# A change to a kernel

A Trainium2 kernel in raw Bass. Each change is traced through the code before it is run; then its result is given, and at the end why.

## The inputs

From the reference program:

~~~python
D_MODEL = 1024
BATCH = 1
SEQ = 256
DEPTH = 1
GRID_W = 64
CTX_LEN = 256
NORM_EPS = 1e-6
ROPE_BASE = 10000.0
MASK_VALUE = -1e30
DA_HEADS = 4
DA_HEAD_DIM = 64
Q_BLOCK = 128
WA_HEADS = 8
WA_KV_HEADS = 2
WA_GROUP = WA_HEADS // WA_KV_HEADS
WA_HEAD_DIM = 64
WINDOW = 128
BAND_BLOCK = WINDOW
QA_COLS = DA_HEADS * 2 * DA_HEAD_DIM
KA_COLS = DA_HEADS * 2 * DA_HEAD_DIM
VA_COLS = DA_HEADS * 2 * DA_HEAD_DIM
QB_COLS = WA_HEADS * WA_HEAD_DIM
KB_COLS = WA_KV_HEADS * WA_HEAD_DIM
VB_COLS = WA_KV_HEADS * WA_HEAD_DIM
IN_COLS = QA_COLS + KA_COLS + VA_COLS + QB_COLS + KB_COLS + VB_COLS
SPLIT_POINTS = [QA_COLS, QA_COLS + KA_COLS, QA_COLS + KA_COLS + VA_COLS,
                QA_COLS + KA_COLS + VA_COLS + QB_COLS,
                QA_COLS + KA_COLS + VA_COLS + QB_COLS + KB_COLS]
DA_OUT = DA_HEADS * 2 * DA_HEAD_DIM
WA_OUT = WA_HEADS * WA_HEAD_DIM
MIX_WIDTH = DA_OUT + WA_OUT
N_EXPERTS = 32
TOP_K = 4
D_EXPERT = 1024
SWIGLU_LIMIT = 7.0
MOBA_HEADS = 8
def setup_inputs(seed=0):
    out = dict(first_inputs(seed))
    for name, value in second_inputs(seed + 1).items():
        if name != "x":
            out[name + "_2"] = value
    return out
def setup_inputs(seed=0):
    import zlib
    import numpy as np
    out = dict(_drawn_inputs(seed))
    spreads = {}
    factors = {'norm1_g': 2.961,
     'lam_k1': 8.0,
     'lam_q2': 8.0,
     'sink': 64.0,
     'b_router': 3.815,
     'b_gate_up': 8.0,
     'b_down': 22.104,
     'norm_mem_2': 3.091,
     'ffn_conv_b_2': 3.446,
     'subln_g': 3.0,
     'swa_sinks_2': 4.478}
    for name, (base, spread) in spreads.items():
        noise = np.random.default_rng([zlib.crc32(name.encode()), seed]).standard_normal(out[name].shape)
        drawn = base * np.exp(spread * noise) if base else spread * noise
        out[name] = __import__('jax').numpy.asarray(drawn.astype(out[name].dtype))
    for name, factor in factors.items():
        out[name] = (out[name] * factor).astype(out[name].dtype)
    return out
~~~

## The kernel

This version passes the check below. Parts that the changes do not touch are left out, as marked.

~~~python
from contextlib import ExitStack
import numpy as np
import concourse.bass as bass
from concourse import mybir
F32 = mybir.dt.float32
I32 = mybir.dt.int32
U32 = mybir.dt.uint32
ALU = mybir.AluOpType
ACT = mybir.ActivationFunctionType
AX = mybir.AxisListType
P = 128
D = 1024
KC = D // P
T = 256
TT = T // P
GRID_W = 64
EPS = 1e-6
# ... lines 18 to 32 left out
RING = 6
# ... lines 34 to 46 left out
AT_HX = 2048
AT_YT = 6144
# ... lines 49 to 67 stand in the diff
def build(nc, io, out):
    ctx = ExitStack()
    with ctx:
        def sb(name, shape, dt=F32):
            return ctx.enter_context(nc.sbuf_tensor(name, shape, dt))
        def sem(name):
            return ctx.enter_context(nc.semaphore(name))
        ring = sb("ring", [P, RING, SLOT])
        small = sb("small", [P, SMALL_N])
        arena = sb("arena", [P, ARENA])
# ... lines 78 to 88 left out
        tot = sb("tot", [P, 2])
        rsum = sb("rsum", [P, 2, 2])
        fneg = sb("fneg", [P, 1])
        oss = sb("oss", [P, 4])
        nrm = sb("nrm", [P, 2, T])
# ... lines 94 to 105 left out
        ps = ctx.enter_context(nc.psum_tensor("ps", [P, 8, 512], F32))
        bias_rows = nc.dram_tensor("bias_rows", [16, 512], F32)
        def col(name):
            at, width = SMALL_AT[name]
            return small[:, at:at + width]
        def buf(at, *shape):
            n = 1
            for s in shape:
                n *= s
            v = arena[:, at:at + n]
            if len(shape) == 2:
                return v.rearrange("p (a b) -> p a b", a=shape[0])
            if len(shape) == 3:
                return v.rearrange("p (a b c) -> p a b c", a=shape[0], b=shape[1])
            return v
        def slot(u, a):
            return ring[:, u % RING, :].rearrange("p (a n) -> p a n", a=a)
# ... lines 123 to 125 left out
        hx = buf(AT_HX, KC, 2 * T)
        yT = buf(AT_YT, KC, T)
        qa, ka = buf(AT_QA, 4, T), buf(AT_KA, 4, 2 * T)
        qb, kb = buf(AT_QB, 4, T), buf(AT_KB, 2, 2 * T)
        va, vb = buf(AT_VA, 4, 512), buf(AT_VB, 4, P)
# ... lines 131 to 137 stand in the diff
        lamw = buf(AT_LAM, 2, HD)
        pick = arena[:, AT_PICK:AT_PICK + TT * TOP_K * N_EXPERTS].rearrange("p (a b c) -> p a b c", a=TT, b=TOP_K)
        gates_t = arena[0:N_EXPERTS, AT_GT:AT_GT + T]
        hx2, hx2tm = buf(AT_HX2, KC, T), buf(AT_HX2TM, TT, D)
        xg, sgt, s_hot = buf(AT_XG, KC, 2 * SLOTS), buf(AT_SGT, T), buf(AT_S, TT, 2, SLOTS)
        sg_hot, esel = buf(AT_SG, TT, 2 * SLOTS), buf(AT_SEL, SLOTS)
        memT, bias = buf(AT_MEM, KC, T), buf(AT_BIAS, 8, 384)
# ... lines 145 to 150 stand in the diff
        q_sw, k_sw, v_sw = buf(AT_QSW, 4, T), buf(AT_KSW, 2, T), buf(AT_VSW, TT, P)
        q_me = buf(AT_QME, 4, T)
        s_c, e_c, p_c = buf(AT_S2, 2, 2, T), buf(AT_E2, 2, 2, T), buf(AT_P2, 2, 2, T)
        pT_c = [buf(AT_PT2 + 512 * b, 2, 2, P) for b in range(2)]
        oT = [buf(AT_OMB, 4, T), buf(AT_OSW, 4, T), buf(AT_OME, 4, T)]
# ... lines 156 to 162 left out
        slot_full = [sem(f"slot_full{i}") for i in range(RING)]
        ada_mm, moe_units, more_units = sem("ada_mm"), sem("moe_units"), sem("more_units")
        mem_in, bgu_in, bdn_in = sem("mem_in"), sem("bgu_in"), sem("bdn_in")
        bias_out, bias_in, sw_bias_in = sem("bias_out"), sem("bias_in"), sem("sw_bias_in")
# ... lines 167 to 169 left out
        brow_mm, brow_set = sem("brow_mm"), sem("brow_set")
        sq_set, sq_used = sem("sq_set"), sem("sq_used")
        ms_set, root_set = sem("ms_set"), sem("root_set")
        lam_set, lame_set, subln_set = sem("lam_set"), sem("lame_set"), sem("subln_set")
        ada_row, ada_t, ada_col = sem("ada_row"), sem("ada_t"), sem("ada_col")
# ... lines 175 to 181 stand in the diff
        out_mm, x1_set = sem("out_mm"), sem("x1_set")
        hx2_pre, hx2_set = sem("hx2_pre"), sem("hx2_set")
# ... lines 184 to 186 left out
        rank_mm, rank_set, most_set = sem("rank_mm"), sem("rank_set"), sem("most_set")
# ... lines 188 to 193 stand in the diff
        mix_mm, mix_set, x3_set, h2_set = sem("mix_mm"), sem("mix_set"), sem("x3_set"), sem("h2_set")
# ... lines 195 to 212 left out
        def blocks(w, c0, width):
            return w.rearrange("(k p) n -> p k n", p=P)[:, :, c0:c0 + width]
# ... lines 215 to 217 left out
        w_in2, w_kv, w_out2 = io["w_in_2"][0], io["w_mem_kv_2"][0], io["w_out_2"][0]
        w_up, w_down2 = io["w_ffn_up_2"][0], io["w_ffn_down_2"][0]
        w_gu, w_dn = io["w_gate_up"][0], io["w_down"][0]
        first = [blocks(w_mod, 512 * u, 512) for u in range(4)]
        U_IN = len(first)
        first += [blocks(w_in, 512 * u, 512) for u in range(4)] + [blocks(w_in, 2048, 256)]
        U_MOD2 = len(first)
# ... lines 225 to 235 stand in the diff
        V_OUT = U_C + len(second)
        second += [blocks(w_out2, 512 * u, 512) for u in range(2)]
        V_UP = U_C + len(second)
        second += [blocks(w_up, 512 * u, 512) for u in range(FC // 2)]
        V_DN = U_C + len(second)
# ... lines 241 to 246 left out
        def filled(u):
            return 16 * (u // RING + 1)
# ... lines 249 to 255 left out
        N_DA, N_AT = 8, 16
        def step_a(a):
            return (a // 4, a % 4) if a < N_DA else ((a - N_DA) % 2, (a - N_DA) // 2)
        def p_upto(a):
            return a + 1 if a < N_DA else N_DA + 2 * (a - N_DA + 1)
# ... lines 261 to 268 left out
        def turn(kind, a, c=0):
            return TURNS.index((kind, a, c))
# ... lines 271 to 286 stand in the diff
                count[0] += 1
                ins.then_inc(done, 1)
                engine.wait_ge(done, count[0])
            return link
        block = ctx.enter_context(nc.Block())
# ... lines 292 to 299 stand in the diff
        def _(sp):
            def load(u, dst, src):
                if u >= RING:
                    sp.wait_ge(*freed[u - RING])
                sp.dma_start(dst, src).then_inc(slot_full[u % RING], 16)
            gu_rows = w_gu.rearrange("e (k p) n -> e p k n", p=P)
            dn_rows = w_dn.rearrange("e (k p) n -> e p k n", p=P)
            def expert_unit(e, q):
                if q < 4:
                    return slot(U_MOE + q, 2), gu_rows[e, :, 2 * q:2 * q + 2, :]
# ... lines 310 to 315 stand in the diff
                load(U_MOE + q, *expert_unit(0, q))
            with sp.Fori(1, N_EXPERTS) as e:
                for q in range(UNITS_EXPERT):
                    sp.wait_ge(moe_units, e * UNITS_EXPERT + (q + 1 - RING))
                    sp.dma_start(*expert_unit(e, q)).then_inc(slot_full[(U_MOE + q) % RING], 16)
            sp.wait_ge(most_set, 1)
            count = sp.value_load(most_i[0:1, 0:1], min_val=0, max_val=T)
            with sp.If(count > SLOTS):
                sp.wait_ge(moe_units, UNITS_EXPERT * N_EXPERTS)
                with sp.Fori(0, ROUNDS_MORE) as r:
                    with sp.Fori(0, N_EXPERTS) as e:
                        sp.wait_ge(more_units, r * (UNITS_EXPERT * N_EXPERTS) + e * UNITS_EXPERT + 1)
                        for q in range(UNITS_EXPERT):
                            sp.dma_start(*expert_unit(e, q)).then_inc(more_full[(U_MOE + q) % RING], 16)
# ... lines 330 to 332 left out
            for k in range(KC):
                sp.wait_ge(o_set, k + 1)
                sp.dma_start(out[:, k, :], xT[:, k, :]).then_inc(o_out, 16)
            sp.wait_ge(o_out, 16 * KC)
# ... lines 337 to 344 left out
        @block.gpsimd
# ... lines 346 to 358 stand in the diff
            bias_loads(pool, 1, sw_bias_in)
        @block.tensor
        def _(pe):
            def mm(out_, lhsT, rhs, start, stop, **kw):
                return nc.tensor.matmul(out_, lhsT, rhs, start=start, stop=stop, **kw)
# ... lines 364 to 367 left out
            def sum_squares(norm, src, bank, width):
                for k in range(KC):
                    pe.wait_ge(sq_set, KC * norm + k + 1)
                    mm(ps[:, bank, 0:width], ones[:], src[:, k % 2, :], k == 0, k == KC - 1).then_inc(sq_used, 1)
# ... lines 372 to 374 left out
            def ada_rows(n, bank):
                u = n if n < 4 else U_MOD2 + n - 4
                w = slot(u, KC)
                pe.wait_ge(slot_full[u % RING], filled(u))
# ... lines 379 to 385 left out
            def ada_turn(n, bank):
# ... lines 387 to 389 left out
                nc.tensor.transpose(ps[:, bank, 0:P], modrow[:, n % 2, :], ident).then_inc(ada_t, 1)
            pe.wait_ge(cs_set, 1)
# ... lines 392 to 397 stand in the diff
                    pe.wait_ge(proj_dve, upto(ROPED, n - 2))
                    if upto(COPIED, n - 2):
                        pe.wait_ge(proj_act, upto(COPIED, n - 2))
                bank = n % 2
                u = U_IN + {"qa": 0, "ka": 1, "va": 2, "qb": 3, "kb": 4, "vb": 4}[name]
                pe.wait_ge(slot_full[u % RING], filled(u))
# ... lines 404 to 437 left out
            def scores(a):
                qt, j = step_a(a)
                b = a % 2
                if a == 0:
# ... lines 442 to 447 stand in the diff
                if a >= 2:
                    pe.wait_ge(exp_set, 2 * (a - 1))
                for c in range(2):
                    half = slice(HD * c, HD * c + HD)
                    q = (qa if a < N_DA else qb)[half, j, P * qt:P * qt + P]
                    k = ka[half, j, :] if a < N_DA else kb[half, j // 2, :]
                    last = mm(ps[:, 4 + 2 * b + c, :], q, k, True, True)
                last.then_inc(sc_mm, 1)
            def turn_bank(kind, a, c=0):
# ... lines 457 to 463 stand in the diff
                    pe.wait_ge(p_set, p_upto(a) if a < N_DA else p_upto(a - 1) + c + 1)
                for kt in range(4):
                    last = nc.tensor.transpose(ps[:, 2, P * kt:P * kt + P], src[:, P * kt:P * kt + P], ident)
                last.then_inc(pt_mm, 1)
            def values(a):
                qt, j = step_a(a)
                pe.wait_ge(pt_set, turn("p", a, int(a >= N_DA)) + 1)
# ... lines 471 to 487 left out
            for a in range(N_AT + 2):
# ... lines 489 to 505 left out
                if N_DA < a <= N_AT:
# ... lines 507 to 512 stand in the diff
            for n in range(4):
                u = U_OUT + n // 2
                w = slot(u, KC)
                pe.wait_ge(slot_full[u % RING], filled(u))
                if n >= 2:
                    pe.wait_ge(x1_set, 2 * (n - 1))
                for c in range(2):
                    m = 2 * (n % 2) + c
                    for k in range(KC):
                        last = mm(ps[:, n % 2, T * c:T * c + T], w[:, k, P * m:P * m + P], yT[:, k, :],
# ... lines 523 to 528 stand in the diff
                        pe.wait_ge(hx2_set, k + 1)
                    last = mm(ps[:, 3, 32 * t:32 * t + 32], hx2[:, k, P * t:P * t + P],
                              col("w_router")[:, 32 * k:32 * k + 32], k == 0, k == KC - 1)
                last.then_inc(log_mm, 1)
            pe.wait_ge(x1_set, KC)
            for n in range(4):
# ... lines 535 to 537 left out
                for c in range(4):
# ... lines 539 to 544 stand in the diff
                if t:
                    mm(ps[:, 4, 32 * t:32 * t + 32], ones[:], chosen[:, 0, :], False, True)
            for t in range(TT):
                last = mm(ps[:, 4, 64:96], ones[:], chosen[:, t, :], t == 0, t == TT - 1)
            last.then_inc(rank_mm, 1)
# ... lines 550 to 564 stand in the diff
            def round_pe(S, r):
# ... lines 566 to 645 left out
            with if_more(pe):
# ... lines 647 to 653 stand in the diff
                u, c0 = C_UNIT[name] if name != "gate" else (V_IN + 6 + i // 2, 0)
                m0 = 2 * (i % 2)
                w = ring[:, u % RING, 0:2048].rearrange("p (k n) -> p k n", k=KC) if u == V_IN + 4 else slot(u, KC)
# ... lines 657 to 667 stand in the diff
                                last = mm(ps[HD * half:HD * half + HD, n % 2, T * c:T * c + T],
                                          w[:, k, HD * c:HD * c + HD], src[:, k, :], k == 0, k == KC - 1)
# ... lines 670 to 690 stand in the diff
                b = a % 2
                if a % 8 == 0:
                    pe.wait_ge(c_act, (C_EARLY, C_EARLY + 4, C_EARLY + 6)[kind])
# ... lines 694 to 706 left out
            def turn_c(a):
                kind, j, qt, keys, heads = step_c(a)
# ... lines 709 to 717 left out
            def values_c(a):
                kind, j, qt, keys, heads = step_c(a)
# ... lines 720 to 806 left out
        def _(act):
# ... lines 808 to 819 left out
            def square(norm, k, dst, src):
                if k >= 2:
                    act.wait_ge(sq_used, KC * norm + k - 1)
                A(dst, src, ACT.Square).then_inc(sq_set, 1)
            def root(norm):
                act.wait_ge(ms_set, norm + 1)
                A(nrm[:, 1], nrm[:, 0], ACT.Sqrt).then_inc(root_set, 1)
            act.wait_ge(x_in, 16)
            act.wait_ge(ctx_in, 16)
            for k in range(KC):
                if k >= 2:
                    act.wait_ge(sq_used, k - 1)
                A(sq[:, k % 2, 0:T], xT[:, k], ACT.Square)
                A(sq[:, k % 2, T:2 * T], hx[:, k, T:2 * T], ACT.Square).then_inc(sq_set, 1)
            act.wait_ge(ms_set, 1)
            A(rope1, shuf, ACT.Sqrt).then_inc(root_set, 1)
            def ada_copy(n, bank):
                act.wait_ge(ada_mm, n + 1)
                if n >= 2:
                    act.wait_ge(ada_t, n - 1)
# ... lines 840 to 845 stand in the diff
                  scale=scale1[:, k, 1:2]).then_inc(hx_c, 1)
            def copy_job(n):
# ... lines 848 to 851 left out
                if name in ("ka", "kb"):
                    dst = ka if name == "ka" else kb
                    act.wait_ge(proj_dve, upto(ROPED, n))
                    A(dst[:, i, T:2 * T], ps[:, n % 2, T:2 * T], ACT.Copy).then_inc(proj_act, 1)
                elif name == "va":
                    A(va[:, i], ps[:, n % 2, :], ACT.Copy).then_inc(proj_act, 1)
                else:
                    A(vb, ps[:, n % 2, :].rearrange("p (a b) -> p a b", a=4), ACT.Copy).then_inc(proj_act, 1)
            for n in range(EARLY):
                copy_job(n)
            act.wait_ge(subln_set, 1)
            def copy_turn(kind, s, c=0):
                act.wait_ge(pt_mm, turn(kind, s, c) + 1)
                src = ps[:, 2, :].rearrange("p (a b) -> p a b", a=4)
                if kind == "y":
                    A(yT[:, 0:4, P * s:P * s + P], src, ACT.Copy, scale=subln_s[:, 0:1]).then_inc(pt_set, 1)
                else:
                    if s >= 2:
                        act.wait_ge(pv_mm, s - 1)
                    A(pT_a[s % 2][:, c], src, ACT.Copy).then_inc(pt_set, 1)
            for a in range(N_AT + 2):
                if a < N_AT:
# ... lines 874 to 880 stand in the diff
                    if a >= N_DA:
                        for c in range(2):
                            A(esink[:, b, c:c + 1], col("sink")[:, 2 * j + c:2 * j + c + 1], ACT.Exp,
                              bias=negm[:, b, c:c + 1]).then_inc(sinkexp_set, 1)
# ... lines 885 to 893 left out
                if a - 2 in (3, 7):
                    act.wait_ge(pv_mm, a - 1)
                    if a - 2 == 7:
                        act.wait_ge(pt_mm, turn("y", 0) + 1)
                    A(y_da, ps[:, 3, :], ACT.Copy).then_inc(ov_set, 1)
                    act.wait_ge(ov_set, (a - 2) // 4 + 1)
                    A(o_sq, y_da, ACT.Square).then_inc(osq_set, 1)
                if a - 2 >= N_DA:
                    qt, j = step_a(a - 2)
                    act.wait_ge(pv_mm, a - 1)
                    A(yT[:, 4 + j, P * qt:P * qt + P], ps[:, 3, 0:P], ACT.Copy).then_inc(pv_set, 1)
                if N_DA < a <= N_AT:
                    copy_turn("p", a - 1, 1)
# ... lines 907 to 913 stand in the diff
            for k in range(KC):
# ... lines 915 to 920 stand in the diff
            act.wait_ge(bgu_zero, 1)
            act.dma_start(b_gu[0:N_EXPERTS], io["b_gate_up"][0]).then_inc(bgu_in, 16)
            for n in range(4):
                act.wait_ge(tm_mm, n + 1)
                A(hx2tm[:, n // 2, 512 * (n % 2):512 * (n % 2) + 512], ps[:, n % 2, :], ACT.Copy).then_inc(tm_set, 1)
            act.wait_ge(top_set, 1)
# ... lines 927 to 938 stand in the diff
                def copy_gather(half, n):
                    act.wait_ge(S.gather_mm, n)
                    A(xg[:, 4 * half:4 * half + 4, :], ps[:, 2, :].rearrange("p (a b) -> p a b", a=4),
                      ACT.Copy).then_inc(S.x_ready, 1)
                for half in range(2):
                    copy_gather(half, r * 34 + (half + 1))
                with act.Fori(0, N_EXPERTS // 2) as i:
                    for j in range(2):
# ... lines 947 to 950 left out
                        A(sgt, ps[:, 3, 0:T], ACT.Copy).then_inc(S.sgt_ready, 1)
# ... lines 952 to 964 left out
            def copy_c(n):
                name, i = C_JOBS[n]
                act.wait_ge(c_mm, n + 1)
                src = ps[:, n % 2, :]
                pair = src.rearrange("p (a b) -> p a b", a=2)
                if name == "gate":
                    A(gate[i // 4][:, 2 * (i % 4):2 * (i % 4) + 2], pair, ACT.Sigmoid).then_inc(c_act, 1)
                    return
# ... lines 973 to 995 stand in the diff
                if a < N_C:
                    kind, j, qt, keys, heads = step_c(a)
# ... lines 998 to 1001 left out
                    for c in range(heads):
                        src = s_c[:, b, c, 0:keys] if kind < 2 else ps[:, 4 + 2 * b, 0:keys]
                        A(e_c[:, b, c, 0:keys], src, ACT.Exp, bias=negm[:, b, c:c + 1],
                          scale=MEM_SCALE if kind == 2 else 1.0, accum_out=esum[:, b, c:c + 1]).then_inc(c_exp, 1)
# ... lines 1006 to 1011 left out
                if 1 <= a <= N_C:
                    s = a - 1
                    kind, j, qt, keys, heads = step_c(s)
# ... lines 1015 to 1021 left out
                if a >= 2:
                    kind, j, qt, keys, heads = step_c(a - 2)
# ... lines 1024 to 1056 left out
        def _(dve):
# ... lines 1058 to 1066 left out
            V.tensor_tensor(cs[:, :, 0:2], cvec, csig[:].rearrange("p (k v) -> p k v", v=2),
                            ALU.mult).then_inc(cs_set, 1)
            V.tensor_scalar(subln_s[:], col("subln"), 1.0 - LAM_INIT, None, ALU.mult).then_inc(subln_set, 1)
# ... lines 1070 to 1073 left out
            dve.wait_ge(sq_used, KC)
            V.tensor_scalar(shuf, ps[:, 7, :], 1.0 / D, EPS, ALU.mult, ALU.add).then_inc(ms_set, 1)
            dve.wait_ge(root_set, 1)
            link(V.reciprocal(r1, rope1))
            for k in range(KC):
# ... lines 1079 to 1084 stand in the diff
                b_mod = col("b_mod")[:, 4 * n:4 * n + 4].unsqueeze(2).to_broadcast([P, 4, 2])
# ... lines 1086 to 1091 stand in the diff
                                   ALU.mult).then_inc(scaled1, 1)
            dve.wait_ge(scaled1, 1)
            for k in range(KC):
                V.tensor_scalar(hx[:, k, 0:T], hx[:, k, 0:T], scale1[:, k, 0:1], modcol[:, k, 0:1], ALU.mult,
                                ALU.add).then_inc(hx_x, 1)
            swap16 = [(i + 16) % 32 for i in range(32)]
            def rope(n):
# ... lines 1099 to 1102 left out
                if name in ("qa", "qb"):
                    w, dst = 2 * T, (qa if name == "qa" else qb)[:, 2 * i:2 * i + 2]
                else:
                    w, dst = T, (ka if name == "ka" else kb)[:, i:i + 1, 0:T]
# ... lines 1107 to 1119 left out
            def maxima(a):
# ... lines 1121 to 1129 left out
                if a < N_DA:
                    V.tensor_scalar(negm[:, b], mx[:, b], -QK_SCALE, None, ALU.mult).then_inc(max_set, 1)
                else:
                    link(V.scalar_tensor_tensor(mx[:, b], mx[:, b], QK_SCALE, col("sink")[:, 2 * j:2 * j + 2], ALU.mult,
                                                ALU.max))
                    V.tensor_scalar(negm[:, b], mx[:, b], -1.0, None, ALU.mult).then_inc(max_set, 1)
            def normalise(s):
                b = s % 2
                dve.wait_ge(exp_set, 2 * (s + 1))
# ... lines 1139 to 1155 stand in the diff
                    maxima(a)
                if a >= 1:
                    normalise(a - 1)
# ... lines 1159 to 1165 left out
                if a in (5, 9):
                    dve.wait_ge(osq_set, a // 4)
                    link(V.tensor_reduce(oss[:], heads(o_sq), AX.X, ALU.add))
                    V.tensor_scalar(oss[:], oss[:], 1.0 / P, EPS, ALU.mult, ALU.add).then_inc(oms_set, 1)
                if a in (6, 10):
                    dve.wait_ge(oroot_set, a // 5)
                    link(V.reciprocal(oss[:], oss[:]))
                    V.tensor_tensor(heads(y_da), heads(y_da), oss[:].unsqueeze(2).to_broadcast([P, 4, P]),
                                    ALU.mult).then_inc(yda_set, 1)
            dve.wait_ge(ada_col, 12)
            link(V.scalar_tensor_tensor(scale2[:], modcol[:, 32:40, 0], 1.0, col("norm2_g"), ALU.add, ALU.mult))
            for m in range(KC):
# ... lines 1178 to 1191 stand in the diff
            dve.wait_ge(log_mm, TT)
            V.tensor_tensor(logits[:], ps[:, 3, 0:64].rearrange("p (a b) -> p a b", a=TT),
                            col("b_router").unsqueeze(1).to_broadcast([P, TT, N_EXPERTS]), ALU.add).then_inc(log_set, 1)
# ... lines 1195 to 1198 left out
            V.tensor_scalar(top_n[:], top_v[:, :, 0], -1.0, None, ALU.mult).then_inc(top_set, 1)
# ... lines 1200 to 1229 left out
            def round_dve(S, r, first):
# ... lines 1231 to 1253 left out
                with dve.Fori(0, N_EXPERTS // 2) as i:
                    for j in range(2):
# ... lines 1256 to 1268 left out
                        V.scalar_tensor_tensor(u_e, lin_e, 1.0, g_e, ALU.add, ALU.mult).then_inc(S.u_ready, 1)
                        dve.wait_ge(S.sig_ready, r * 32 + (e + 1))
                        dve.wait_ge(S.u_ready, r * 32 + (e + 1))
                        V.tensor_tensor(a_e, u_e, sig_e, ALU.mult).then_inc(S.a_ready, 1)
                        dve.wait_ge(S.sgt_mm, r * 32 + (e + 1))
                        gated(e + 1)
                dve.wait_ge(S.gather_mm, r * 34 + 34)
# ... lines 1276 to 1284 stand in the diff
            round_dve(MAIN, 0, before_experts)
# ... lines 1286 to 1289 left out
            for m in range(KC):
                V.scalar_tensor_tensor(xT[:, m], ps[:, 4 + m // 2, T * (m % 2):T * (m % 2) + T], modcol[:, 40 + m, 0:1],
                                       xT[:, m], ALU.mult, ALU.add).then_inc(x2_pre, 1)
            inverse_rms(NORM_FINAL, 2)
            for k in range(KC):
                times(xT[:, k], xT[:, k], col("final_g")[:, k:k + 1]).then_inc(x2_set, 1)
# ... lines 1296 to 1298 left out
            def maxima_c(a):
                kind, j, qt, keys, heads = step_c(a)
# ... lines 1301 to 1317 left out
            def normalise_c(s):
                kind, j, qt, keys, heads = step_c(s)
# ... lines 1320 to 1423 left out
def kernel(**inputs):
# ... lines 1425 to 1429 left out
    for name, src in (("b_mod", "b_mod"), ("norm1_g", "norm1_g"), ("norm2_g", "norm2_g"), ("final_g", "final_g"),
                      ("mix_pre", "norm_mix_pre_2"), ("mix_post", "norm_mix_post_2"), ("ffn_pre", "norm_ffn_pre_2"),
                      ("ffn_post", "norm_ffn_post_2"), ("mem_g", "norm_mem_2"), ("subln", "subln_g"),
                      ("conv_w", "ffn_conv_w_2"), ("conv_b", "ffn_conv_b_2")):
# ... lines 1434 to 1437 left out
    for name, src in (("sink", "sink"), ("swa_sink", "swa_sinks_2"), ("b_router", "b_router")):
# ... lines 1439 to 1449 left out
    io = {}
    feeds = {}
    for n, a in arrays.items():
        a = np.ascontiguousarray(a)
        feeds["in_" + n] = a
        io[n] = nc.dram_tensor("in_" + n, a.shape, mybir.dt.from_np(a.dtype), kind="ExternalInput").ap()
# ... lines 1456 to 1459 left out
~~~

## The check

Each version is built for the chip and then run in the instruction-level simulator with its race detector on. The run must end, and the outputs must be finite and agree with the reference within bounds. A version can fail by a data race, a semaphore race, a deadlock, NaN or inf, wrong values, a read of memory that it has not written, or a refusal by the build. The simulator fills memory that was never written with NaN and refuses most reads of bytes that still belong to an earlier tile.

## Change 1, to the kernel above

~~~diff
--- before.py
+++ after.py
@@ -49,19 +49,19 @@
 AT_QA, AT_KA, AT_QB, AT_KB, AT_VA, AT_VB = 8192, 9216, 11264, 12288, 13312, 15360
 AT_CS, AT_ROW = 15872, 16128
 AT_SQ, AT_R, AT_SH, AT_T1 = 16384, 17408, 17920, 18432
-AT_E, AT_P, AT_PT = 18944, 20992, 23040
-AT_BUCKET, AT_BROW = 18944, 20992
+AT_E, AT_MEM, AT_PT = 18944, 20992, 23040
+AT_BUCKET, AT_BROW = 18944, 23552
 AT_HX2, AT_HX2TM = 2048, 4096
 AT_XG, AT_SGT, AT_S, AT_SG, AT_SEL = 6144, 7168, 7424, 7680, 7936
-AT_MEM, AT_BIAS, AT_BGU, AT_BDN = 8192, 10240, 13312, 15360
+AT_KME, AT_VME, AT_BIAS, AT_BGU, AT_BDN = 8192, 9216, 10240, 13312, 15360
 AT_G, AT_LIN, AT_SIGM, AT_U, AT_A, AT_AT, AT_Y = 16384, 16896, 17408, 17920, 18432, 18944, 19456
 AT_PICK, AT_GT, AT_LAM = 19968, 20224, 23040
-AT_SQ2 = 20992
-AT_H, AT_KME, AT_VME, AT_QMB, AT_KMB = 2048, 4096, 5120, 6144, 7168
+AT_SQ2 = 24320
+AT_H, AT_QMB, AT_KMB = 2048, 6144, 7168
 AT_VMB, AT_VSW, AT_KSW, AT_QSW, AT_QME = 13312, 14336, 14592, 15104, 16128
 AT_S2, AT_E2, AT_P2, AT_PT2, AT_OMB = 17152, 18176, 19200, 20224, 21248
 AT_OSW, AT_OME = 6144, 7168
-AT_GMB, AT_GSW, AT_GME = 8192, 22272, 10240
+AT_GMB, AT_GSW, AT_GME = 4096, 22272, 10240
 AT_MERGED, AT_MIX, AT_SQ3 = 13312, 15360, 17408
 AT_FT, AT_UB, AT_GELU, AT_SQ4 = 4096, 9728, 11776, 12288
 ARENA = 25088
@@ -131,7 +131,7 @@
         cs, modrow = buf(AT_CS, KC, 32), buf(AT_ROW, 2, P)
         sq, r1 = buf(AT_SQ, 2, 512), buf(AT_R, 512)
         shuf, rope1 = buf(AT_SH, 512), buf(AT_T1, 512)
-        e_a, p_a = buf(AT_E, 2, 2, 512), buf(AT_P, 2, 2, 512)
+        e_a = buf(AT_E, 2, 2, 512)
         pT_a = [buf(AT_PT + 1024 * b, 2, 4, P) for b in range(2)]
         o_sq, y_da = buf(AT_SQ, 512), buf(AT_SQ + 512, 512)
         buckets, brow = buf(AT_BUCKET, 1040), buf(AT_BROW, 2, 512)
@@ -145,6 +145,7 @@
         b_gu, b_dn = buf(AT_BGU, 2 * D_EXPERT), buf(AT_BDN, D)
         g_e, lin_e, sig_e, u_e, a_e = (buf(x, 512) for x in (AT_G, AT_LIN, AT_SIGM, AT_U, AT_A))
         aT_e, y_e = buf(AT_AT, 4, P), buf(AT_Y, 512)
+        sq_m = buf(AT_PT + 1024, 2, T)
         sq2, sq3, sq4 = buf(AT_SQ2, 2, T), buf(AT_SQ3, 2, T), buf(AT_SQ4, 2, T)
         h, k_me, v_me = buf(AT_H, KC, T), buf(AT_KME, 4, T), buf(AT_VME, TT, 512)
         q_mb, k_mb, v_mb = buf(AT_QMB, 4, T), buf(AT_KMB, 4, T), buf(AT_VMB, TT, 512)
@@ -175,7 +176,7 @@
         hx_x, hx_c, xr_set, scaled1 = sem("hx_x"), sem("hx_c"), sem("xr_set"), sem("scaled1")
         proj_mm, proj_dve, proj_act = sem("proj_mm"), sem("proj_dve"), sem("proj_act")
         sc_mm, max_set, exp_set, p_set = sem("sc_mm"), sem("max_set"), sem("exp_set"), sem("p_set")
-        sinkexp_set, rsum_set = sem("sinkexp_set"), sem("rsum_set")
+        sinkexp_set = sem("sinkexp_set")
         pt_mm, pt_set, pv_mm, pv_set = sem("pt_mm"), sem("pt_set"), sem("pv_mm"), sem("pv_set")
         ov_set, osq_set, oms_set, oroot_set, yda_set = (sem("ov_set"), sem("osq_set"), sem("oms_set"),
                                                         sem("oroot_set"), sem("yda_set"))
@@ -188,6 +189,7 @@
         gt_mm, gt_set, mem_set = sem("gt_mm"), sem("gt_set"), sem("mem_set")
         x2_pre, x2_set, h_set = sem("x2_pre"), sem("x2_set"), sem("h_set")
         c_mm, c_act = sem("c_mm"), sem("c_act")
+        kv_mm, kv_act = sem("kv_mm"), sem("kv_act")
         c_sc, c_max, c_exp, c_sink, c_p = sem("c_sc"), sem("c_max"), sem("c_exp"), sem("c_sink"), sem("c_p")
         c_pt, c_pts, c_pv, c_pvs = sem("c_pt"), sem("c_pts"), sem("c_pv"), sem("c_pvs")
         br_mm, br_used, mg_set = sem("br_mm"), sem("br_used"), sem("mg_set")
@@ -225,11 +227,12 @@
         first += [blocks(w_mod, 512 * u, 512) for u in range(4, 12)]
         U_OUT = len(first)
         first += [blocks(w_out, 512 * u, 512) for u in range(2)]
+        U_KV = len(first)
+        first += [blocks(w_kv, 512 * u, 512) for u in range(2)]
         U_MOE = len(first)
         U_C = U_MOE + UNITS_EXPERT * N_EXPERTS
-        second = [blocks(w_kv, 512 * u, 512) for u in range(2)]
-        V_IN = U_C + len(second)
-        second += [blocks(w_in2, 512 * u, 512) for u in range(4)] + [blocks(w_in2, 2048, 256)]
+        V_IN = U_C
+        second = [blocks(w_in2, 512 * u, 512) for u in range(4)] + [blocks(w_in2, 2048, 256)]
         second += [blocks(w_in2, 2304 + 512 * u, 512) for u in range(7)]
         V_BR = U_C + len(second)
         second += [rows(io[n][0], 0, 4) for n in ("w_branch_moba_2", "w_branch_swa_2", "w_branch_mem_2")]
@@ -271,16 +274,16 @@
         ADA_STEP = 5
         def ada_at(a):
             return 4 + a - ADA_STEP if ADA_STEP <= a < ADA_STEP + 8 else None
-        C_JOBS = ([("kme", 0), ("kme", 1), ("vme", 0), ("vme", 1), ("qmb", 0), ("qmb", 1), ("kmb", 0), ("kmb", 1),
+        C_JOBS = ([("qmb", 0), ("qmb", 1), ("kmb", 0), ("kmb", 1),
                    ("vmb", 0), ("vmb", 1), ("qsw", 0), ("qsw", 1), ("ksw", 0), ("vsw", 0), ("qme", 0), ("qme", 1)]
                   + [("gate", i) for i in range(12)])
-        C_EARLY, N_C = 10, 24
+        C_EARLY, N_C = 6, 24
         def c_filler(a):
             return C_EARLY + a if a < 14 else (C_EARLY + a - 2 if 16 <= a < 20 else None)
         def step_c(a):
             kind, j, qt = a // 8, a % 8 // 2, a % 2
             return kind, j, qt, (T if kind == 2 else P * (qt + 1)), (1 if kind == 2 else 2)
-        NORM1, NORM2, NORM_MEM, NORM_FINAL, NORM_PRE, NORM_POST, NORM_FFN, NORM_LAST = range(8)
+        NORM1, NORM_MEM, NORM2, NORM_FINAL, NORM_PRE, NORM_POST, NORM_FFN, NORM_LAST = range(8)
         def chain(engine, done):
             count = [0]
             def link(ins):
@@ -292,8 +295,9 @@
         freed = [(ada_mm, n + 1) for n in range(4)]
         freed += [(proj_mm, 2), (proj_mm, 6), (proj_mm, 10), (proj_mm, 12), (proj_mm, 15)]
         freed += [(ada_mm, n + 1) for n in range(4, 12)] + [(out_mm, 2), (out_mm, 4)]
+        freed += [(kv_mm, 2), (kv_mm, 4)]
         freed += [(moe_units, n + 1) for n in range(UNITS_EXPERT * N_EXPERTS)]
-        freed += [(c_mm, 2 * n + 2) for n in range(14)]
+        freed += [(c_mm, 2 * n + 2) for n in range(12)]
         freed += [(br_mm, 4 * n + 4) for n in range(3)] + [(mix_mm, 2), (mix_mm, 4)]
         freed += [(up_mm, 2 * n + 2) for n in range(FC // 2)] + [(dn_mm, n + 1) for n in range((FC + 3) // 4)]
         @block.sync
@@ -310,6 +314,7 @@
                 return slot(U_MOE + q, 4), dn_rows[e, :, 4 * (q - 4):4 * (q - 4) + 4, :]
             sp.dma_start(xT, io["xT"]).then_inc(x_in, 16)
             sp.dma_start(hx[:, :, T:2 * T], io["ctxT"]).then_inc(ctx_in, 16)
+            sp.dma_start(memT, io["memT"]).then_inc(mem_in, 16)
             for u, src in enumerate(first):
                 load(u, unit_dst(u, src), src)
             for q in range(UNITS_EXPERT):
@@ -346,13 +351,6 @@
         def _(pool):
             nc.gpsimd.memset(ones[:], 1.0).then_inc(ones_set, 1)
             nc.gpsimd.memset(cs, 0.0).then_inc(cs_zero, 1)
-            for a in range(N_DA, N_AT):
-                b = a % 2
-                pool.wait_ge(rsum_set, a - N_DA + 1)
-                pool.wait_ge(pt_mm, turn("p", a - 2, int(a - 2 >= N_DA)) + 1)
-                for c in range(2):
-                    nc.gpsimd.tensor_scalar(p_a[:, b, c], e_a[:, b, c], rsum[:, b, c:c + 1], 1.0,
-                                            ALU.mult, ALU.mult).then_inc(p_set, 1)
             pool.wait_ge(pv_mm, N_AT)
             nc.gpsimd.memset(b_gu, 0.0).then_inc(bgu_zero, 1)
             pool.wait_ge(c_max, 8)
@@ -392,6 +390,9 @@
             for n in range(4):
                 ada_rows(n, 5)
                 ada_turn(n, 6)
+                if n == 0:
+                    pe.wait_ge(ms_set, NORM1 + 1)
+                    sum_squares(NORM_MEM, sq_m, 7, T)
             def project(n):
                 name, i = JOBS[n]
                 if n >= 2:
@@ -442,6 +443,7 @@
                     pe.wait_ge(proj_dve, upto(ROPED, EARLY - 1))
                     pe.wait_ge(proj_act, upto(COPIED, EARLY - 1))
                     pe.wait_ge(ada_col, 4)
+                    pe.wait_ge(ms_set, NORM_MEM + 1)
                 if a == N_DA:
                     pe.wait_ge(proj_dve, len(ROPED))
                     pe.wait_ge(proj_act, len(COPIED))
@@ -457,7 +459,7 @@
                 n = turn(kind, a, c)
                 if n:
                     pe.wait_ge(pt_set, n)
-                src = y_da if kind == "y" else p_a[:, a % 2, c]
+                src = y_da if kind == "y" else e_a[:, a % 2, c]
                 if kind == "y":
                     pe.wait_ge(yda_set, a + 1)
                 else:
@@ -507,6 +509,25 @@
                     turn_bank("p", a - 1, 1)
                 if a in (7, 11):
                     turn_bank("y", a // 8)
+            def memory_job(n):
+                u, i, bank = U_KV + n // 2, n % 2, 6 + n % 2
+                w = slot(u, KC)
+                if n == 0:
+                    pe.wait_ge(exp_set, 2 * N_AT)
+                    pe.wait_ge(mem_set, KC)
+                if n >= 2:
+                    pe.wait_ge(kv_act, n - 1)
+                pe.wait_ge(slot_full[u % RING], filled(u))
+                if n < 2:
+                    for c in range(2):
+                        m = 2 * i + c
+                        for k in range(KC):
+                            last = mm(ps[:, bank, T * c:T * c + T], w[:, k, P * m:P * m + P], memT[:, k, :],
+                                      k == 0, k == KC - 1)
+                else:
+                    for k in range(KC):
+                        last = mm(ps[:, bank, :], memT[:, k, P * i:P * i + P], w[:, k, :], k == 0, k == KC - 1)
+                last.then_inc(kv_mm, 1)
             pe.wait_ge(ada_col, 12)
             pe.wait_ge(pt_set, len(TURNS))
             pe.wait_ge(pv_set, N_AT - N_DA)
@@ -523,6 +544,7 @@
                                   k == 0, k == KC - 1)
                 last.then_inc(out_mm, 1)
             sum_squares(NORM2, sq2, 2, T)
+            memory_job(0)
             for t in range(TT):
                 for k in range(KC):
                     if t == 0:
@@ -539,6 +561,7 @@
                     last = nc.tensor.transpose(ps[:, n % 2, P * c:P * c + P], hx2[:, 4 * half + c, P * t:P * t + P],
                                                ident)
                 last.then_inc(tm_mm, 1)
+            memory_job(1)
             pe.wait_ge(route_set, 1)
             for t in range(TT):
                 mm(ps[:, 4, 32 * t:32 * t + 32], col("tri"), chosen[:, t, :], True, t == 0)
@@ -550,15 +573,16 @@
             for t in range(TT):
                 last = nc.tensor.transpose(ps[0:32, 5, P * t:P * t + P], gates[:, t, 0:N_EXPERTS], ident)
             last.then_inc(gt_mm, 1)
+            memory_job(2)
+            memory_job(3)
             pe.wait_ge(gt_set, 1)
             pe.wait_ge(bdn_in, 16)
             pe.wait_ge(most_set, 1)
+            pe.wait_ge(kv_act, 4)
             for m in range(KC):
                 mm(ps[:, 4 + m // 2, T * (m % 2):T * (m % 2) + T], b_dn[0:N_EXPERTS, P * m:P * m + P], gates_t[:],
                    m % 2 == 0, False, skip_group_check=True)
             pe.wait_ge(ms_set, NORM2 + 1)
-            sum_squares(NORM_MEM, sq2, 2, T)
-            pe.wait_ge(ms_set, NORM_MEM + 1)
             pe.wait_ge(tm_set, 4)
             pe.wait_ge(log_set, 1)
             pe.wait_ge(bgu_in, 16)
@@ -647,7 +671,7 @@
                 pe.sem_inc(more_units, 1)
                 with pe.Fori(0, ROUNDS_MORE) as r:
                     round_pe(MORE, r)
-            C_UNIT = {"kme": (U_C, 0), "vme": (U_C + 1, 0), "qmb": (V_IN, 0), "kmb": (V_IN + 1, 0), "vmb": (V_IN + 2, 0),
+            C_UNIT = {"qmb": (V_IN, 0), "kmb": (V_IN + 1, 0), "vmb": (V_IN + 2, 0),
                       "qsw": (V_IN + 3, 0), "ksw": (V_IN + 4, 0), "vsw": (V_IN + 4, P), "qme": (V_IN + 5, 0)}
             def project_c(n):
                 name, i = C_JOBS[n]
@@ -657,11 +681,11 @@
                 pe.wait_ge(slot_full[u % RING], filled(u))
                 if n >= 2:
                     pe.wait_ge(c_act, n - 1)
-                src = memT if name in ("kme", "vme") else h
+                src = h
                 for c in range(2):
                     o = ps[:, n % 2, T * c:T * c + T]
                     for k in range(KC):
-                        if n == 4 and c == 0:
+                        if n == 0 and c == 0:
                             pe.wait_ge(h_set, k + 1)
                         if name == "ksw":
                             for half in range(2):
@@ -670,21 +694,16 @@
                         elif name == "vsw":
                             last = mm(ps[:, n % 2, P * c:P * c + P], src[:, k, P * c:P * c + P], w[:, k, P:2 * P],
                                       k == 0, k == KC - 1)
-                        elif name in ("vme", "vmb"):
+                        elif name == "vmb":
                             if c == 0:
                                 last = mm(ps[:, n % 2, :], src[:, k, P * i:P * i + P], w[:, k, :], k == 0, k == KC - 1)
                         else:
                             last = mm(o, w[:, k, P * (m0 + c):P * (m0 + c) + P], src[:, k, :], k == 0, k == KC - 1)
                 last.then_inc(c_mm, 1)
-            pe.wait_ge(mem_set, KC)
-            project_c(0)
-            project_c(1)
             sum_squares(NORM_FINAL, sq2, 2, T)
-            project_c(2)
             pe.wait_ge(ms_set, NORM_FINAL + 1)
             sum_squares(NORM_PRE, sq2, 2, T)
-            project_c(3)
-            for n in range(4, C_EARLY):
+            for n in range(C_EARLY):
                 project_c(n)
             def scores_c(a):
                 kind, j, qt, keys, heads = step_c(a)
@@ -840,6 +859,11 @@
                 A(modrow[:, n % 2], ps[:, bank, 0:P], ACT.Copy).then_inc(ada_row, 1)
             for n in range(4):
                 ada_copy(n, 5)
+                if n == 0:
+                    act.wait_ge(mem_in, 16)
+                    for k in range(KC):
+                        square(NORM_MEM, k, sq_m[:, k % 2], memT[:, k])
+                    root(NORM_MEM)
             act.wait_ge(scaled1, 1)
             for k in range(KC):
                 A(hx[:, k, T:2 * T], hx[:, k, T:2 * T], ACT.Identity, bias=modcol[:, k, 1:2],
@@ -874,7 +898,7 @@
                     b, j = a % 2, step_a(a)[1]
                     act.wait_ge(max_set, a + 1)
                     if a >= 2:
-                        act.wait_ge(p_set, p_upto(a - 2))
+                        act.wait_ge(pt_mm, turn("p", a - 2, int(a - 2 >= N_DA)) + 1)
                     for c in range(2):
                         A(e_a[:, b, c], ps[:, 4 + 2 * b + c, :], ACT.Exp, bias=negm[:, b, c:c + 1], scale=QK_SCALE,
                           accum_out=esum[:, b, c:c + 1]).then_inc(exp_set, 1)
@@ -907,7 +931,6 @@
                 if a in (7, 11):
                     copy_turn("y", a // 8)
             act.wait_ge(pv_mm, N_AT)
-            act.dma_start(memT, io["memT"]).then_inc(mem_in, 16)
             act.dma_start(b_dn[0:N_EXPERTS], io["b_down"][0]).then_inc(bdn_in, 16)
             act.wait_ge(bias_out, 16)
             bias_loads(act, 0, bias_in)
@@ -915,6 +938,11 @@
                 act.wait_ge(x1_set, k + 1)
                 square(NORM2, k, sq2[:, k % 2], xT[:, k])
             root(NORM2)
+            def copy_memory(n):
+                act.wait_ge(kv_mm, n + 1)
+                dst = k_me[:, 2 * n:2 * n + 2] if n < 2 else v_me[:, n - 2]
+                src = ps[:, 6 + n % 2, :]
+                A(dst, src.rearrange("p (a b) -> p a b", a=2) if n < 2 else src, ACT.Copy).then_inc(kv_act, 1)
             for k in range(KC):
                 act.wait_ge(hx2_pre, k + 1)
                 A(hx2[:, k], hx2[:, k], ACT.Identity, bias=modcol[:, 24 + k, 0:1]).then_inc(hx2_set, 1)
@@ -927,12 +955,12 @@
             for t in range(TT):
                 A(top_e[:, t], top_v[:, t, 0:TOP_K], ACT.Exp, bias=top_n[:, t:t + 1],
                   accum_out=top_s[:, t:t + 1]).then_inc(tope_set, 1)
+            copy_memory(0)
             act.wait_ge(gt_mm, 1)
             A(gates_t[:], ps[0:N_EXPERTS, 5, 0:T], ACT.Copy).then_inc(gt_set, 1)
-            act.wait_ge(mem_in, 16)
-            for k in range(KC):
-                square(NORM_MEM, k, sq2[:, k % 2], memT[:, k])
-            root(NORM_MEM)
+            copy_memory(1)
+            copy_memory(2)
+            copy_memory(3)
             def round_act(S, r):
                 A(y_e, small[:, SMALL_AT["cos"][0]:SMALL_AT["cos"][0] + 512], ACT.Copy, scale=0.0).then_inc(S.y_ready, 1)
                 A(sgt, cos, ACT.Copy, scale=0.0).then_inc(S.sgt_ready, 1)
@@ -973,23 +1001,20 @@
                 if name == "vsw":
                     dst, src = v_sw, ps[:, n % 2, 0:2 * P].rearrange("p (a b) -> p a b", a=2)
                 elif name[0] == "v":
-                    dst = (v_me if name == "vme" else v_mb)[:, i]
+                    dst = v_mb[:, i]
                 else:
-                    to = {"kme": k_me, "qmb": q_mb, "kmb": k_mb, "qsw": q_sw, "ksw": k_sw, "qme": q_me}[name]
+                    to = {"qmb": q_mb, "kmb": k_mb, "qsw": q_sw, "ksw": k_sw, "qme": q_me}[name]
                     dst, src = to[:, 2 * i:2 * i + 2], pair
                 A(dst, src, ACT.Copy).then_inc(c_act, 1)
-            copy_c(0)
-            copy_c(1)
             for k in range(KC):
                 act.wait_ge(x2_pre, k + 1)
                 square(NORM_FINAL, k, sq2[:, k % 2], xT[:, k])
             root(NORM_FINAL)
-            copy_c(2)
             for k in range(KC):
                 act.wait_ge(x2_set, k + 1)
                 square(NORM_PRE, k, sq2[:, k % 2], xT[:, k])
             root(NORM_PRE)
-            for n in range(3, C_EARLY):
+            for n in range(C_EARLY):
                 copy_c(n)
             exps = 0
             for a in range(N_C + 2):
@@ -1079,6 +1104,14 @@
                 V.tensor_tensor(hx[:, k, 0:T], xT[:, k], r1[:, 0:T], ALU.mult)
                 last = V.tensor_tensor(hx[:, k, T:2 * T], hx[:, k, T:2 * T], r1[:, T:2 * T], ALU.mult)
             link(last)
+            rinv = nrm[:, 0]
+            def inverse_rms(norm, bank):
+                dve.wait_ge(sq_used, KC * (norm + 1))
+                V.tensor_scalar(nrm[:, 0], ps[:, bank, 0:T], 1.0 / D, EPS, ALU.mult, ALU.add).then_inc(ms_set, 1)
+                dve.wait_ge(root_set, norm + 1)
+                link(V.reciprocal(rinv, nrm[:, 1]))
+            def times(dst, src, g):
+                return V.scalar_tensor_tensor(dst, src, g, rinv, ALU.mult, ALU.mult)
             def ada_columns(n, bank):
                 dve.wait_ge(ada_t, n + 1)
                 src = ps[:, bank, 0:P].rearrange("p (j v) -> p j v", j=4)[:, :, 0:2]
@@ -1086,6 +1119,10 @@
                 V.tensor_tensor(modcol[:, 4 * n:4 * n + 4, :], src, b_mod, ALU.add).then_inc(ada_col, 1)
             for n in range(4):
                 ada_columns(n, 6)
+                if n == 0:
+                    inverse_rms(NORM_MEM, 7)
+                    for k in range(KC):
+                        times(memT[:, k], memT[:, k], col("mem_g")[:, k:k + 1]).then_inc(mem_set, 1)
             dve.wait_ge(ada_col, 4)
             V.scalar_tensor_tensor(scale1[:], modcol[:, 8:16, :], 1.0,
                                    col("norm1_g").unsqueeze(2).to_broadcast([P, KC, 2]), ALU.add,
@@ -1139,17 +1176,16 @@
                 if s < N_DA:
                     link(V.reciprocal(rsum[:, b], esum[:, b]))
                     link(V.tensor_tensor(fneg[:], rsum[:, b, 1:2], neg_lam, ALU.mult))
-                    if s >= 2:
-                        dve.wait_ge(pt_mm, turn("p", s - 2) + 1)
-                    link(V.tensor_scalar(p_a[:, b, 1], e_a[:, b, 1], fneg[:, 0:1], None, ALU.mult))
-                    V.scalar_tensor_tensor(p_a[:, b, 0], e_a[:, b, 0], rsum[:, b, 0:1], p_a[:, b, 1], ALU.mult,
+                    link(V.tensor_scalar(e_a[:, b, 1], e_a[:, b, 1], fneg[:, 0:1], None, ALU.mult))
+                    V.scalar_tensor_tensor(e_a[:, b, 0], e_a[:, b, 0], rsum[:, b, 0:1], e_a[:, b, 1], ALU.mult,
                                            ALU.add).then_inc(p_set, 1)
                 else:
                     dve.wait_ge(sinkexp_set, 2 * (s - N_DA + 1))
-                    if s > N_DA:
-                        dve.wait_ge(rsum_set, s - N_DA)
                     link(V.tensor_tensor(tot[:], esum[:, b], esink[:, b], ALU.add))
-                    V.reciprocal(rsum[:, b], tot[:]).then_inc(rsum_set, 1)
+                    link(V.reciprocal(rsum[:, b], tot[:]))
+                    for c in range(2):
+                        V.tensor_scalar(e_a[:, b, c], e_a[:, b, c], rsum[:, b, c:c + 1], None,
+                                        ALU.mult).then_inc(p_set, 1)
             dve.wait_ge(bias_out, 16)
             for a in range(N_AT + 1):
                 if a < N_AT:
@@ -1178,14 +1214,6 @@
                 dve.wait_ge(out_mm, m // 2 + 1)
                 V.scalar_tensor_tensor(xT[:, m], ps[:, m // 2 % 2, T * (m % 2):T * (m % 2) + T], modcol[:, 16 + m, 0:1],
                                        xT[:, m], ALU.mult, ALU.add).then_inc(x1_set, 1)
-            rinv = nrm[:, 0]
-            def inverse_rms(norm, bank):
-                dve.wait_ge(sq_used, KC * (norm + 1))
-                V.tensor_scalar(nrm[:, 0], ps[:, bank, 0:T], 1.0 / D, EPS, ALU.mult, ALU.add).then_inc(ms_set, 1)
-                dve.wait_ge(root_set, norm + 1)
-                link(V.reciprocal(rinv, nrm[:, 1]))
-            def times(dst, src, g):
-                return V.scalar_tensor_tensor(dst, src, g, rinv, ALU.mult, ALU.mult)
             inverse_rms(NORM2, 2)
             for k in range(KC):
                 times(hx2[:, k], xT[:, k], scale2[:, k:k + 1]).then_inc(hx2_pre, 1)
@@ -1276,9 +1304,6 @@
                 dve.wait_ge(S.sg_ready, r * 33 + 33)
                 dve.wait_ge(S.round_done, r + 1)
             def before_experts():
-                inverse_rms(NORM_MEM, 2)
-                for k in range(KC):
-                    times(memT[:, k], memT[:, k], col("mem_g")[:, k:k + 1]).then_inc(mem_set, 1)
                 dve.wait_ge(bias_in, 16 * BIAS_LOADS)
                 flat = arena[:, AT_BIAS:AT_BIAS + 8 * 384]
                 link(V.stream_shuffle(flat, flat, reverse32))
~~~

### Trace

1. Hunks in order.
- Arena offsets: `AT_MEM` 20992 replaces `AT_P`; `AT_BROW` 23552; `AT_KME`/`AT_VME` 8192/9216; `AT_SQ2` 24320; `AT_GMB` 4096.
- `p_a` goes and `e_a` is used in place; `sq_m` is added at `AT_PT + 1024`.
- Semaphore `rsum_set` goes; `kv_mm` and `kv_act` arrive.
- The two `w_kv` units move from `second` to `first`; `freed`, `C_JOBS`, `C_EARLY` and the norm numbering follow.
- SP loads `memT` at the start; the Pool normalise loop goes.
- PE: NORM_MEM sum in bank 7 after ada turn 0; `memory_job(0..3)` in banks 6 and 7; phase C is reordered.
- ACT: squares and root for NORM_MEM early; exp waits on `pt_mm`; `copy_memory(0..3)`.
- DVE: NORM_MEM early; `normalise` writes `e_a` in place for all 16 steps.

2. Arena ranges. `memT` is 8*256 = 2048 floats, 20992..23040. `e_a` ends at 20992 and PT begins at 23040. `AT_PICK` and `AT_GT` end at 20480. `sq2` is 24320..24832, inside PT and below 25088. `k_me` is 8192..9216 and `v_me` 9216..10240; `bias` starts at 10240 and `esel` begins at 7936, below. `gate[0]` at 4096..6144 lies where `hx2tm` was. `gate[1]` is 22272..24320, just under `sq2`. No printed name lives at 20992..23040 before the memory jobs finish, now that `brow` and `p_a` have left.

3. `brow` is 2*512 floats, 23552..24576. `sq_m` is 24064..24576, exactly its second half. Is the pair ordered? `sq_m` is written by ACT right after `ada_copy(0)` and read by PE in `sum_squares(NORM_MEM, sq_m, 7, T)`. The producer of `brow`, its matmul and the DMA that raises `bias_out` all stand in left-out lines. If the matmul for `brow` follows the ada turns on PE, matmuls complete in program order, and a writer waiting on `brow_mm` comes after every `sq_m` read. If the row work is earlier, the ACT write has no printed wait on `bias_out`. The printed lines do not decide; this remains an open risk.

4. `brow` and the buckets against attention. `dve.wait_ge(bias_out, 16)` precedes the DVE loop. ACT's exp(0) waits `max_set` 1, which DVE raises after that wait, so `e_a` cannot overwrite the buckets too soon. `pT_a` copies follow `pt_mm`, which follows `p_set`, again after it. Both are closed.

5. Early NORM_MEM counts. NORM1 leaves `sq_set` 8, `sq_used` 8, `ms_set` 1 and `root_set` 1. ACT's square k=0,1 need no wait, since `sq_m` is separate from `sq`; k=2 waits `sq_used` 9, k=7 waits 14. PE waits `sq_set` 9..16. DVE waits `sq_used` 16, sets `ms_set` 2, ACT waits 2 and sets `root_set` 2, DVE waits 2. NORM2 is now 2, so it starts at 17, and its `ms_set` is 3. The calls occur in this order on all three engines.

6. Can those three engines stall? PE finishes `ada_turn(0)` after ACT's `ada_copy(0)`, then needs `ms_set` 1, which DVE raised before `ada_columns`. ACT needs `mem_in` 16, from SP's third DMA, issued with no ring wait. DVE needs `ada_t` 1, then `sq_used` 16. No cycle. Bank 7 held the NORM1 sum; `pe.wait_ge(ms_set, NORM1 + 1)` orders its read before the new write. Before scores use bank 7, `pe.wait_ge(ms_set, NORM_MEM + 1)` orders the second read.

7. `memT` scaled in place: DVE starts after `sq_used` 16, and each `sq_used` follows the ACT square that read `memT`. `inverse_rms` and `times` are defined before their first call now, and `link` orders the reciprocal before `times`, the case where the Trainium skill's Vector engine page warns that the drain does not protect a same-engine read after write.

8. In-place `normalise`, s=0: both exps are awaited (`exp_set` 2). `e_a[:, 0, 1]` is scaled under `link`, then `e_a[:, 0, 0]` is formed, `p_set` 1. PE transposes `e_a[:, 0, 0]`. At s=8 the link after the reciprocal covers `rsum`, then two `tensor_scalar` raise `p_set` to 9 and 10. PE waits `p_upto(7) + c + 1`, which is 9 and 10. At s=15 the values are 23 and 24. The output exactly covers the input, so splitting over two ports does no harm. Every increment comes from DVE alone.

9. Does exp overwrite `e_a` too early? For a=2 ACT waits `pt_mm` for turn p 0; for a=10 it waits `turn("p", 8, 1) + 1`, the second transpose. That transpose follows `p_set`, so DVE's reads of `e_a`, `esum` and `esink` are over as well. For the window heads, ACT has already waited for that turn in the previous trip, `copy_turn("p", a - 1, 1)`, so the new wait adds no cycle there. In the DA steps the copy is in left-out lines, but PE reaches the turn of a-2 needing only work of earlier steps, their scores and exps among it.

10. Removing the Pool loop takes away `rsum_set` waits on DVE and Pool only; no printed wait on it remains. `pool.wait_ge(pv_mm, N_AT)` still guards the memset.

11. Ring units. `first` is 4+5+8+2+2 = 21, so U_KV = 19 and U_MOE = 21. Unit 19 waits `freed[13]`, `(ada_mm, 9)`; unit 20 waits `(ada_mm, 10)`. Expert units 21..26 wait `freed[15..20]`: `ada_mm` 11 and 12, `out_mm` 2 and 4, `kv_mm` 2 and 4. `second` opens with 12 units, and there are 12+12 = 24 jobs, `c_mm` 2..24. The list agrees.

12. Memory jobs. Job 0 waits `exp_set` 32, so banks 6 and 7 have been read (exp follows the maxima). Job 2 waits `kv_act` 1, from `copy_memory(0)`, which ACT does before waiting `gt_mm`. Job 3 waits `kv_act` 2, from `copy_memory(1)`, after `gt_mm`, which PE raised before job 2. No cycle. `pe.wait_ge(kv_act, 4)` precedes the `b_dn` matmuls into banks 4..7, so the copies and PE writes do not meet in a bank. In each bank the first column half is complete before the second half's start clears the bits, as the PSUM page of the Trainium skill requires.

13. `k_me` and `v_me` overwrite `qa` and `ka`; the copies follow `kv_mm`, after all scores on PE. Phase C reads them on PE after `kv_act` 4.

14. Phase C. Thresholds 6, 10, 12 match qmb/kmb/vmb, then qsw/ksw/vsw, then qme. Fillers give 6..19 and 20..23. The `h_set` wait moves to n=0, now the first reader of `h`. NORM_FINAL's first `sq2` write follows root(NORM2), hence `ms_set` 3, hence PE's reads. Gate copies into 4096 follow `c_mm` of jobs after the experts, so `hx2tm` is finished.

15. Weighing: every printed chain closes on counts, banks and ranges. The riskiest new access is `sq_m` sharing bytes with `brow[1]`, closed if the row matmul comes later on PE in unseen lines; a data race there is the main alternative. The riskiest visible one is exp into `e_a`, closed by the `pt_mm` wait. The forecast is a pass.

Verdict before the run: it passes the check (chance of passing: 73 in 100).

### Result

The version failed with a data race.

~~~text
RaceCondition: Single-core race (core 0)
WRITE(arena) without proper synchronization with prior op READ(arena) that updates bias_out to 16, but this WRITE only waited on bias_out >= 0. The prior op is SDMA packets on HWDGE queue of Activation (qActDynamicHW) engines 0,1,2,3,4,5,6,7 (#2 on engine 0).
Prior Instruction I-3728 : ACT DMACopy wait:S[brow_set]>=2 out=[dt.float32@bias_rows_set:[[512, 8], [4096, 2], [1, 512]]] in=[dt.float32@arena_set+23552:[[25088, 8], [512, 2], [1, 512]]] queue=qActDynamicHW mode=Copy oob_is_err=True cce_op=AluOpType.bypass single_packet=False ant_dge_precooked=True  update:S[bias_out]+=16
Current Instruction I-3762 : ACT Activation wait:S[mem_in]>=16 out=[dt.float32@arena_set+24064:[[25088, 128], [1, 256]]] in=[dt.float32@arena_set+20992:[[25088, 128], [1, 256]], 0, 1, 0] func=ActivationFunctionType.Square  update:S[sq_set]++1
~~~

## Trying a fix

Step 3 found this overlap: the `bias_out` DMA reads `brow` from 23552, and ACT's first `Square` writes `sq_m` at 24064 after waiting only for `mem_in`. ACT must wait for `bias_out` 16 there, which needs no guess about unseen free ranges.

~~~diff
--- before.py
+++ after.py
@@ -862,4 +862,5 @@
                 if n == 0:
                     act.wait_ge(mem_in, 16)
+                    act.wait_ge(bias_out, 16)
                     for k in range(KC):
                         square(NORM_MEM, k, sq_m[:, k % 2], memT[:, k])
~~~

The full count of 16 means that the DMA has read all of `brow` before either half of `sq_m` is written. The message shows the DMA issued by ACT itself ahead of the squares, after its own `brow_set` wait, so the new wait depends on nothing later and closes no cycle. No count or address changes. The remaining risk is another fault, hidden by this first one, in phase C or in left-out lines. Chance of passing: 85 in 100.

The patched version passed the check.

The pass confirms that waiting for `bias_out` 16 before the squares closes the reported race; the patched version was not run on a chip. It cures the fault, and gives up any overlap of the `brow` DMA with those squares. "after waiting only for `mem_in`" is false of ACT: `ada_copy(0)` had already waited on `ada_mm`, though that does not cover the DMA. A disjoint place runs from 24576, where `brow` ends, to `ARENA`.

## Why change 1 failed

The Trainium skill's DMA page gives the rule: only the full completion count shows that a transfer is done, so ACT's having issued the DMA does not order its reads before ACT's later writes. In the passing kernel `sq_m` did not exist, and `brow` shared bytes with `p_a`, first written by DVE after `dve.wait_ge(bias_out, 16)`. A chip could be harmed: squares could replace bias rows before they are read. How often was not measured.

The trace in hindsight. Step 3 computed the exact overlap and named "no printed wait on `bias_out`", then left it as "The printed lines do not decide", and step 15 forecast a pass although that risk stayed open.

The order could be narrowed from the print. `dve.wait_ge(bias_out, 16)` stands before the DVE attention loop, so the DMA must be issued before attention. DMAs are issued from SP, ACT or POOL. Pool's printed early part has no such DMA, and SP's unprinted lines follow the expert loops, too late for that wait. That leaves ACT, where the printed stretch from the NORM1 squares through the `ada_copy` loop issues none, so the likely place is ahead of it, and nothing printed there waits on `bias_out`. Step 3's case of a later `brow` matmul would have been sound, with every use of `sq_m` ahead of the DMA. It cannot hold here: ACT issues the DMA after its `brow_set` wait and ahead of the squares, so the `brow` matmul comes before them too.

Step 5 is also false: "ACT's square k=0,1 need no wait, since `sq_m` is separate from `sq`" considered `sq` alone and ignored `brow`, the buffer that does share the bytes. The patched version adds the wait there.

To carry over. When a change places a new scratch buffer over the source of an outgoing DMA, show that the two are ordered: for instance that the scratch use is over before the source is filled, or that a wait on that DMA's full completion count lies on the path to the first write. That the same engine issued the DMA does not replace the second.
